# A change to a kernel

A Trainium2 kernel in raw Bass. Each change is traced through the code before it is run; then its result is given, and at the end why.

## The inputs

From the reference program:

~~~python
D_MODEL = 1024
BATCH = 1
SEQ = 1024
DEPTH = 1
D_CONV = 512
CONV_K = 3
N_HEADS = 8
HEAD_DIM = 64
D_ATTN = N_HEADS * HEAD_DIM
N_IDX_HEADS = 8
IDX_DIM = 64
TOPK_MAX = 256
Q_BLOCK = 128
N_BUCKETS = 32
MAX_EXACT = 16
MAX_DISTANCE = 128
D_FF = -(-8 * D_MODEL // (3 * 256)) * 256
EPS = 1e-6
PROJ_SIZES = (
    D_CONV, D_CONV, D_CONV,
    D_ATTN, HEAD_DIM, HEAD_DIM,
    N_IDX_HEADS * IDX_DIM, IDX_DIM,
    N_IDX_HEADS,
    D_MODEL, D_MODEL,
)
N_PROJ = int(sum(PROJ_SIZES))
PROJ_SPLITS = [int(v) for v in np.cumsum(PROJ_SIZES)[:-1]]
DEPTH_2 = 2
N_A = DEPTH_2 // 2
N_B = DEPTH_2 - N_A
EXPAND = 2
A_WIDTH = EXPAND * D_MODEL
POOL_WINDOWS = (2, 4, 8, 16)
N_POOL_GROUPS = len(POOL_WINDOWS)
GROUP_WIDTH = A_WIDTH // N_POOL_GROUPS
N_HEADS_2 = D_MODEL // HEAD_DIM
N_KV_HEADS = max(1, N_HEADS_2 // 8)
GQA_GROUPS = N_HEADS_2 // N_KV_HEADS
B_WIDTH = N_HEADS_2 * HEAD_DIM
WINDOW = 128
BLOCK = 128
NEG_INF = -1e30
_drawn_inputs = setup_inputs
def setup_inputs(seed=0):
    out = dict(first_inputs(seed))
    for name, value in second_inputs(seed + 1).items():
        if name != "x":
            out[name + "_2"] = value
    return out
def setup_inputs(seed=0):
    import zlib
    import numpy as np
    out = dict(_drawn_inputs(seed))
    spreads = {}
    factors = {'b_gate': 8.0,
     'g_ffn': 4.18,
     'g_final': 2.687,
     'norm_g_2': 4.14,
     'ada_b_2': 3.817,
     'a_scale_2': 3.036,
     'kv_norm_g_2': 8.0,
     'kv_ada_b_2': 8.0,
     'b_sinks_2': 37.023,
     'rel_bias_2': 3.197}
    for name, (base, spread) in spreads.items():
        noise = np.random.default_rng([zlib.crc32(name.encode()), seed]).standard_normal(out[name].shape)
        drawn = base * np.exp(spread * noise) if base else spread * noise
        out[name] = __import__('jax').numpy.asarray(drawn.astype(out[name].dtype))
    for name, factor in factors.items():
        out[name] = (out[name] * factor).astype(out[name].dtype)
    return out
~~~

## The kernel

This version passes the check below. Parts that the changes do not touch are left out, as marked.

~~~python
from contextlib import ExitStack
import numpy as np
import concourse.bass as bass
from concourse import mybir
F32 = mybir.dt.float32
FR = mybir.dt.float32r
ALU = mybir.AluOpType
ACT = mybir.ActivationFunctionType
AXX = mybir.AxisListType.X
S = 1024
NT = 8
DFF = 2816
# ... lines 13 to 15 left out
NEG = -1.0e30
# ... lines 17 to 19 left out
V_GMIX, V_GFFN, V_GFIN, V_NORM, V_ADAB, V_KVG, V_KVB, V_SCALE, V_GATE, V_CONV, V_C, V_FIN2 = (
    0, 8, 16, 24, 40, 88, 96, 112, 128, 144, 156, 164)
V_ALL = 172
class Tok:
    __slots__ = ("eng", "idx", "sem", "val", "needed")
    def __init__(self, eng=None, idx=None, sem=None, val=None):
        self.eng, self.idx, self.sem, self.val, self.needed = eng, idx, sem, val, False
class Later:
    def matmul(self, *a, **k):
        return lambda e: e.matmul(*a, **k)
    def transpose(self, *a, **k):
        return lambda e: e.transpose(*a, **k)
    def activation(self, *a, **k):
        return lambda e: e.activation(*a, **k)
    def tensor_tensor(self, *a, **k):
        return lambda e: e.tensor_tensor(*a, **k)
    def scalar_tensor_tensor(self, *a, **k):
        return lambda e: e.scalar_tensor_tensor(*a, **k)
    def tensor_scalar(self, *a, **k):
        return lambda e: e.tensor_scalar(*a, **k)
    def tensor_copy(self, *a, **k):
        return lambda e: e.tensor_copy(*a, **k)
    def reciprocal(self, *a, **k):
        return lambda e: e.reciprocal(*a, **k)
    def memset(self, *a, **k):
        return lambda e: e.memset(*a, **k)
    def affine_select(self, *a, **k):
        return lambda e: e.affine_select(*a, **k)
    def max(self, *a, **k):
        return lambda e: e.max(*a, **k)
    def match_replace(self, *a, **k):
        return lambda e: e.match_replace(*a, **k)
    def tensor_tensor_reduce(self, *a, **k):
        return lambda e: e.tensor_tensor_reduce(*a, **k)
    def tensor_reduce(self, *a, **k):
        return lambda e: e.tensor_reduce(*a, **k)
LATER = Later()
class Queues:
# ... lines 58 to 60 left out
    def op(self, eng, fn, *after):
        fn = fn(LATER)
        t = Tok(eng, len(self.q[eng]))
        self.q[eng].append((fn, flat(after), t, None))
        return t
    def load(self, out, in_, sem, *after, eng="sp"):
        self.dma[sem] = self.dma.get(sem, 0) + 16
        t = Tok(sem=sem, val=self.dma[sem])
        self.q[eng].append((lambda e: e.dma_start(out, in_), flat(after), t, sem))
        return t
    def last(self, *engs):
        return [self.q[e][-1][2] for e in engs if self.q[e]]
    def emit(self, nc, ctx):
# ... lines 74 to 79 left out
        for e, q in self.q.items():
            n = 0
            for _, _, t, sem in q:
                if sem is None and t.needed:
# ... lines 84 to 87 left out
        def run(e, name):
            seen = {}
            for fn, after, t, sem in self.q[name]:
# ... lines 91 to 95 left out
                if sem is not None:
# ... lines 97 to 106 left out
        def _(e):
            run(e, "pe")
        @block.scalar
        def _(e):
            run(e, "act")
        @block.vector
        def _(e):
            run(e, "dve")
        @block.gpsimd
        def _(e):
# ... lines 117 to 127 left out
class Slot:
    def __init__(self, t, name):
        self.t, self.name, self.free = t, name, []
class Ring:
    def __init__(self, slots):
        self.slots, self.n = slots, 0
    def take(self):
        s = self.slots[self.n % len(self.slots)]
        self.n += 1
        return s
class Net:
    def __init__(self, nc, A, out, consts, plan, mem):
        self.nc, self.A, self.out, self.C, self.plan, self.mem = nc, A, out, consts, plan, mem
        self.Q = Queues()
        self.units = []
        self.n_dma = self.n_split = 0
# ... lines 144 to 149 stand in the diff
            self.mem[key] = self.nc.alloc_sbuf_tensor_at(
                name, [parts, cols], dt, offset=BASE + tile * T + off)
        return self.mem[key]
    def main(self, name, i, dt=F32, cols=S, off=0):
        return self.at(name, MAIN + i, cols, dt, off)
    def dram(self, name, shape):
        if name not in self.mem:
            self.mem[name] = self.nc.dram_tensor(name, shape, F32)
        return self.mem[name].ap()
    def setup(self):
        self.raw = [Slot(self.at(f"raw{i}", i), f"raw{i}") for i in range(3)]
        self.wh = [Slot(self.at(f"wh{i}", 3 + i, dt=FR), f"wh{i}") for i in range(3)]
        self.wl = [Slot(self.at(f"wl{i}", 6 + i, dt=FR), f"wl{i}") for i in range(3)]
        self.tmp = Ring([Slot(self.at(f"tmp{i}", 10 + i), f"tmp{i}") for i in range(5)])
        if "ps" not in self.mem:
            self.mem["ps"] = [self.nc.alloc_psum_tensor(f"ps{i}", [128, S], F32) for i in range(4)]
        self.ps = Ring([Slot(t, f"ps{i}") for i, t in enumerate(self.mem["ps"])])
# ... lines 167 to 171 left out
        self.ident = small("ident", 128)
        self.ones = small("ones", 128)
        self.flip = small("flip", 128)
        self.vec = small("vec", V_ALL)
        self.mod = small("mod", 64)
        self.gs = small("gs", 24)
        self.iw = small("iw", 64)
        self.cact = small("cact", 8)
        self.r8 = small("r8", 16)
        self.eps = small("eps", 1)
        self.st = small("st", 128)
        self.m8 = small("m8", 16)
        self.sk = small("sk", 16)
        self.invc = small("invc", 16 * 4)
        assert o[0] <= T, o[0]
        self.oneh = self.at("oneh", 51, 384, parts=32)
# ... lines 188 to 203 stand in the diff
        v, h, lo = raw.t[:, 0:cols], wh.t[:, 0:cols], wl.t[:, 0:cols]
        a = self.Q.op("act", lambda e: e.activation(h, v, ACT.Copy), self.loaded[j], wh.free)
        eng = self.lo_eng
# ... lines 207 to 230 stand in the diff
        return [(lambda t: t[:, 0:nk * n].rearrange("p (k n) -> p k n", k=nk), src)]
    def gemm(self, unit, nk, n, acts, col0=0, m=128):
        wh, wl, toks = unit
        ps = self.ps.take()
        WH = wh.t[:, 0:nk * n].rearrange("p (k n) -> p k n", k=nk)
        WL = wl.t[:, 0:nk * n].rearrange("p (k n) -> p k n", k=nk)
        first = list(toks) + list(ps.free)
        ps.free = []
        for k in range(nk):
            hi, lo, atok = acts[k]
            wk, lk = WH[:, k, col0:col0 + m], WL[:, k, col0:col0 + m]
            seq = [(wk, hi, 0), (wk, hi, 1), (wk, lo, 0), (wk, lo, 1), (lk, hi, 0), (lk, hi, 1)]
            for i, (w, a, h) in enumerate(seq):
                o, r = ps.t[0:m, h * 512:h * 512 + 512], a[:, h * 512:h * 512 + 512]
                t = self.Q.op("pe", lambda e, o=o, w=w, r=r, s=(k == 0 and i < 2), z=(k == nk - 1 and i >= 4):
# ... lines 246 to 252 stand in the diff
                      a, after, free)
        return [a, b]
    def split_ps(self, src, hi, lo, *after, scale=1.0, free=()):
        a = self.Q.op("act", lambda e: e.activation(hi, src, ACT.Copy, scale=scale), after, free)
        b = self.Q.op("dve", lambda e: e.scalar_tensor_tensor(
            out=lo, in0=src, scalar=scale, in1=hi.bitcast(F32), op0=ALU.mult, op1=ALU.subtract), a, free)
        return [a, b]
    def prods(self, o, L, R, first, last, after):
        seq = [(L[0], R[0]), (L[0], R[1]), (L[1], R[0])]
        for i, (a, b) in enumerate(seq):
            t = self.Q.op("pe", lambda e, a=a, b=b, s=(first and i == 0), z=(last and i == 2):
                          e.matmul(o, a, b, start=s, stop=z), after if i == 0 else None)
        return t
    def rstd(self, X, xtok):
        Q = self.Q
# ... lines 268 to 282 left out
        ps = self.ps.take()
# ... lines 284 to 287 left out
        ps.free = []
        a = Q.op("act", lambda e: e.activation(self.r8[:, 0:8], ps.t[:, 0:8], ACT.Sqrt,
                                               bias=self.eps[:, 0:1], scale=1.0 / S), m, Q.last("dve"))
        r = Q.op("dve", lambda e: e.reciprocal(self.r8[:, 8:16], self.r8[:, 0:8]), a)
        ps.free = [a]
# ... lines 293 to 304 left out
        rb.free = []
        acc.free, dg.free = [m], [m2]
        return rb, m2
    def scaled(self, X, xtok, rb, rtok, g, hi, lo, free, shift=None):
        Q, toks = self.Q, []
        for j in range(NT):
            s = self.tmp.take()
            a = Q.op("dve", lambda e, j=j, s=s: e.scalar_tensor_tensor(
                out=s.t[:, :], in0=X[j][:, :], scalar=g(j), in1=rb.t[:, :], op0=ALU.mult, op1=ALU.mult),
                xtok[j], rtok, s.free)
            if shift is not None:
                a2 = Q.op("act", lambda e, j=j, s=s: e.activation(s.t[:, :], s.t[:, :], ACT.Identity,
# ... lines 317 to 323 stand in the diff
        return toks
    def acts(self, hi, lo, toks):
        return [(h, l, t) for h, l, t in zip(hi, lo, toks)]
    def build(self):
        Q, A = self.Q, self.A
        self.loaded, self.ready, self.n_w = {}, {}, 0
        self.setup()
        C = self.C
        c0 = [Q.load(self.ident[:, :], C["ident"], "c"), Q.load(self.flip[:, :], C["flip"], "c"), Q.load(self.oneh[:, :], C["oneh"], "c"),
              Q.load(self.rel[:, 0:8], A["rel_bias"], "c"), Q.load(self.rel[:, 8:24], A["rel_bias_2"], "c"),
# ... lines 334 to 339 left out
        for name, r in rows:
# ... lines 341 to 348 left out
            src = flatv.rearrange("(r p) -> r p", p=128)
# ... lines 350 to 358 left out
        X = [self.main(f"xt{j}", 16 + j) for j in range(NT)]
# ... lines 360 to 362 left out
        ps = self.ps.take()
# ... lines 364 to 366 left out
        vv = Q.op("dve", lambda e: e.tensor_copy(self.vec[:, :], ps.t[:, 0:V_ALL]), tv)
        ps.free = [vv]
        va.free = vb.free = [tv]
        vec = lambda base: (lambda j: self.vec[:, base + j:base + j + 1])
        ca = Q.op("act", lambda e: e.activation(self.cact[:, :], self.vec[:, V_C:V_C + 8], ACT.Silu), vv)
        ps = self.ps.take()
# ... lines 373 to 375 left out
        ps.free = [t]
# ... lines 377 to 380 left out
        hi = [self.main(f"ah{j}", j, FR) for j in range(NT)]
        lo = [self.main(f"al{j}", 8 + j, FR) for j in range(NT)]
# ... lines 383 to 385 left out
        qh = [self.main(f"qh{j}", 16 + j, FR) for j in range(4)]
        ql = [self.main(f"ql{j}", 20 + j, FR) for j in range(4)]
        KE, KO, LE, LO = (self.main(f"kp{i}", 24 + i, FR) for i in range(4))
# ... lines 389 to 392 left out
        ps, t = self.gemm(u, 8, 72, h, m=72)
        t = Q.op("act", lambda e, ps=ps: e.activation(kt[0:72, :], ps.t[0:72, :], ACT.Copy), t, dead)
        ps.free = [t]
        ktt = self.k_pads(kt, kt2, (KE, LE, KO, LO), [t, zz], "swap0", [])
        ps = self.ps.take()
# ... lines 398 to 405 left out
        ps.free = [t]
        iwt = t
        qt = []
# ... lines 409 to 414 left out
        smt = {}
# ... lines 416 to 419 left out
        SM = [SMt[:, off[b]:off[b + 1]] for b in range(NT)]
# ... lines 421 to 457 left out
        for j in range(4):
# ... lines 459 to 481 left out
            t2 = Q.op("act", lambda e, ps=ps, x3=x3: e.activation(x3.t[:, :], ps.t[:, :], ACT.Copy), t, x3.free)
# ... lines 483 to 489 left out
        for j in range(16):
# ... lines 491 to 493 left out
            t = Q.op("act", lambda e, ps=ps, g=g, j=j: e.activation(g.t[:, :], ps.t[:, :], ACT.Sigmoid,
                                                                   bias=vec(V_GATE)(j)), t, g.free, vv)
# ... lines 496 to 499 left out
        ps, t = self.gemm(u, 8, 128, h)
        t = Q.op("act", lambda e, ps=ps: e.activation(kt[:, :], ps.t[:, :], ACT.Copy), t, ktt)
        ps.free = [t]
        kvt = t
        ktt = self.k_pads(kt, kt2, (KE, LE, KO, LO), [t], "swap1", index_done)
        qt = []
        for j in range(4):
            u = self.unit(self.w8(W, C_Q + 128 * j))
            ps, t = self.gemm(u, 8, 128, h)
            s = self.tmp.take()
            t = Q.op("act", lambda e, ps=ps, s=s: e.activation(s.t[:, :], ps.t[:, :], ACT.Copy), t, s.free)
            ps.free = [t]
            t = self.split(s.t[:, :], qh[j][:, :], ql[j][:, :], t, free=index_done)
# ... lines 513 to 530 stand in the diff
        oh = [self.main(f"oh{j}", 8 + j, FR) for j in range(4)]
        ol = [self.main(f"ol{j}", 12 + j, FR) for j in range(4)]
        zz = self.zero_v([(VE, 64), (VLE, 64), (VO, 0), (VLO, 0)], projected)
# ... lines 534 to 601 stand in the diff
        ctk = []
        for j in range(4):
            s = self.tmp.take()
            t = Q.load(s.t[:, :], cv[j * 128:j * 128 + 128, :], "ld_" + s.name, s.free, cvt[j])
            t = self.split(s.t[:, :], ch[j][:, :], cl[j][:, :], t, free=attended)
            s.free = t
            ctk.append(t)
        mtile = [24 + j for j in range(12)] + [0, 1, 2, 3]
        mh = [self.main(f"mh{j}", mtile[j], FR) for j in range(8)]
# ... lines 611 to 613 left out
        for j in range(8):
# ... lines 615 to 621 left out
            t2 = Q.load(s2.t[:, :], gd_[1024 + j * 128:1024 + j * 128 + 128, :], "ld_" + s2.name, s2.free, gt[8 + j])
            t = Q.op("dve", lambda e, s=s, ya=ya: e.tensor_tensor(s.t[:, :], ya.t[:, :], s.t[:, :], ALU.mult), t, ta)
            ya.free = [t]
            t2 = Q.op("dve", lambda e, s2=s2, yb=yb: e.tensor_tensor(s2.t[:, :], yb.t[:, :], s2.t[:, :], ALU.mult), t2, tb)
# ... lines 626 to 634 left out
        X = [self.main(f"X{j}", 8 + j) for j in range(NT)]
# ... lines 636 to 645 left out
        hi = [self.main(f"bh{j}", 16 + j, FR) for j in range(NT)]
        lo = [self.main(f"bl{j}", 24 + j, FR) for j in range(NT)]
        gtile = [32, 33, 34, 35, 0, 1, 2, 3, 4, 5, 6, 7]
        self.G = Ring([Slot((self.main(f"gh{i}", gtile[i], FR), self.main(f"gl{i}", gtile[6 + i], FR)), f"g{i}")
                       for i in range(6)])
        rb, rtok = self.rstd(X, xtok)
        done = Q.last("pe")
        for s in self.G.slots:
# ... lines 654 to 659 stand in the diff
        for gi, gn in enumerate(groups):
            tiles = []
            for i in range(gn):
                f = base + i
                u = self.unit(self.w8(A["w_ffn_gate"][0], 128 * f))
                pg, tg = self.gemm(u, 8, 128, h)
                u = self.unit(self.w8(A["w_ffn_up"][0], 128 * f))
                pu, tu = self.gemm(u, 8, 128, h)
                tiles.append(self.glu(pg, tg, pu, tu))
                if i == 0 and pend is not None:
                    self.down(pend, A["w_ffn_down"][0], X, xtok)
# ... lines 671 to 676 stand in the diff
                out=X[j][:, :], in0=X[j][:, :], scalar=vec(V_GFIN)(j), in1=rb.t[:, :], op0=ALU.mult, op1=ALU.mult),
                xtok[j], rtok)]
        rb.free = xtok[7]
        rb, rtok = self.rstd(X, xtok)
        gs = lambda i: (lambda j: self.gs[:, 8 * i + j:8 * i + j + 1])
        md = lambda c: (lambda j: self.mod[:, c + j:c + j + 1])
        htok = self.scaled(X, xtok, rb, rtok, gs(0), hi, lo, Q.last("pe"), shift=md(0))
        h = self.acts(hi, lo, htok)
        Wi = A["a_w_in_2"][0]
        pend = None
        for g in range(4):
            pt = []
# ... lines 689 to 696 left out
            def gated(i, py, ty, pz, tz):
# ... lines 698 to 700 left out
                sc = vec(V_SCALE)(4 * g + i)
# ... lines 702 to 733 left out
        ps, t = self.gemm(u, 8, 128, h)
        t1 = Q.op("act", lambda e, ps=ps: e.activation(kx0[0:64, :], ps.t[0:64, :], ACT.Copy), t, pooled_done)
        t1 = Q.op("act", lambda e, ps=ps: e.activation(kx1[64:128, :], ps.t[64:128, :], ACT.Copy), t, pooled_done)
        ps.free = [t1]
# ... lines 738 to 740 left out
        ps, t = self.gemm(u, 8, 128, h)
        vtt = Q.op("act", lambda e, ps=ps: e.activation(vt_[:, :], ps.t[:, :], ACT.Copy), t, pooled_done)
        ps.free = [vtt]
# ... lines 744 to 748 left out
        qd = self.dram("qd", [2048, S])
        qdt = []
# ... lines 751 to 761 left out
        qz_done = [Q.last("pe", "dve", "act"), xst, htok]
        KP = [self.main(f"k2p{i}", 16 + i, FR) for i in range(4)]
        VP = [self.main(f"v2p{i}", 20 + i, FR) for i in range(4)]
        T2 = self.main("t2", 24, cols=2048)
        ptb = [(self.main(f"p2h{i}", 26 + i, FR), self.main(f"p2l{i}", 28 + i, FR)) for i in range(2)]
        ptf = [qz_done, qz_done]
        qtile = [30, 31, 35, 0]
        qb = [(self.main(f"q2h{i}", qtile[i], FR), self.main(f"q2l{i}", qtile[2 + i], FR)) for i in range(2)]
        qf = [qz_done, qz_done]
        otile = [5, 1, 2, 3, 6, 7, 8, 9, 10, 11, 12, 13, 14, 15, 32, 4]
        oh = [self.main(f"o2h{j}", otile[j], FR) for j in range(8)]
        ol = [self.main(f"o2l{j}", otile[8 + j], FR) for j in range(8)]
# ... lines 774 to 784 stand in the diff
                    sl = slice(half, half + 64)
                    kpt += self.split(kx[sl, :], H[sl, :], Lw[sl, :], kxt, zz, free=prev, eng="dve")
# ... lines 787 to 878 stand in the diff
        for j in range(8):
            u = self.unit(self.w8(A["b_w_out_2"][0], 128 * j))
            ps, t = self.gemm(u, 8, 128, self.acts(oh, ol, ott))
            xl = Q.load(X[j][:, :], xs[j * 128:j * 128 + 128, :], f"xs{j}", att_done, xst[j])
            t = Q.op("dve", lambda e, ps=ps, j=j: e.scalar_tensor_tensor(
                out=X[j][:, :], in0=ps.t[:, :], scalar=md(40)(j), in1=X[j][:, :], op0=ALU.mult, op1=ALU.add), t, xl)
            ps.free = [t]
            xtok.append([t])
# ... lines 887 to 891 left out
        rb.free = xtok[7]
        for i in range(NT):
            ps = self.ps.take()
            for j in range(NT):
                t = Q.op("pe", lambda e, i=i, j=j, ps=ps: e.transpose(
                    ps.t[:, j * 128:j * 128 + 128], X[j][:, i * 128:i * 128 + 128], self.ident[:, :]), xtok[j], ps.free)
            ps.free = []
            s = self.tmp.take()
            t = Q.op("act" if i % 2 else "dve", (lambda e, s=s, ps=ps: e.activation(s.t[:, :], ps.t[:, :], ACT.Copy)) if i % 2 else
# ... lines 901 to 906 stand in the diff
            ps = self.ps.take()
            for i in range(NT):
                t = self.Q.op("pe", lambda e, i=i, j=j, ps=ps: e.transpose(
                    ps.t[:, i * 128:i * 128 + 128], xn[i][0][:, j * 128:j * 128 + 128], self.ident[:, :]),
                    xn[i][1], ps.free, self.ctok)
            a = self.Q.op("act", lambda e, j=j, ps=ps: e.activation(X[j][:, :], ps.t[:, :], ACT.Copy), t, free)
            ps.free = [a]
            toks.append([a])
# ... lines 915 to 922 left out
    def k_pads(self, kt, kt2, pads, after, sem, free):
        KE, LE, KO, LO = pads
        d = self.Q.load(kt2[64:128, :], kt[0:64, :], sem, after)
# ... lines 926 to 928 left out
    def v_pads(self, src, pads, row, n, after):
        VE, VLE, VO, VLO = pads
        ps = self.ps.take()
# ... lines 932 to 936 left out
        for H, L, c in ((VE, VLE, 0), (VO, VLO, 64)):
# ... lines 938 to 942 left out
        ps.free = [t]
        return out
    def table(self, Tt, gd, h0, sem, after):
        Q = self.Q
        src = bass.AP(gd.tensor, gd.offset + h0 * 384, [[1, 128], [384, 8], [1, 256]])
        t = Q.load(Tt[:, :].rearrange("p (h c) -> p h c", h=8), src, sem, after)
# ... lines 949 to 960 left out
    def logits(self, q, K, b, Wd, after):
        ps = self.ps.take()
        c = slice(b * 128, b * 128 + 128)
        for s0 in range(0, Wd, 512):
            s1 = min(s0 + 512, Wd)
            t = self.prods(ps.t[:, s0:s1], (q[0][:, c], q[1][:, c]), (K[0][:, s0:s1], K[1][:, s0:s1]),
                           True, True, [after, ps.free])
        ps.free = []
        return ps, t
    def glu(self, pg, tg, pu, tu):
        Q = self.Q
        s = self.tmp.take()
        a = Q.op("act", lambda e: e.activation(s.t[:, :], pg.t[:, :], ACT.Silu), tg, s.free)
        pg.free = [a]
        a = Q.op("dve", lambda e: e.tensor_tensor(s.t[:, :], s.t[:, :], pu.t[:, :], ALU.mult), a, tu)
        pu.free = [a]
        g = self.G.take()
        t = self.split(s.t[:, :], g.t[0][:, :], g.t[1][:, :], a, free=g.free)
        s.free = t
        return g, t
    def pooled(self, ps, t, g):
        Q, w = self.Q, 2 << g
        u, a, b = self.tmp.take(), self.tmp.take(), self.tmp.take()
        tu = Q.op("act", lambda e: e.activation(u.t[:, :], ps.t[:, :], ACT.Copy), t, u.free)
        ps.free = [tu]
        src, t = u, tu
# ... lines 987 to 998 left out
        gs = self.G.take()
        t2 = self.split(u.t[:, :], gs.t[0][:, :], gs.t[1][:, :], t, free=gs.free)
        u.free, a.free, b.free = t2, [t], [t]
# ... lines 1002 to 1020 left out
        for g, _ in tiles:
# ... lines 1022 to 1043 left out
def kernel(**inputs):
# ... lines 1045 to 1047 left out
    arrays, A, C = {}, {}, {}
# ... lines 1049 to 1051 left out
        A[name] = nc.dram_tensor(f"in_{name}", a.shape, F32, kind="ExternalInput").ap()
    for name, a in constants().items():
        arrays[f"c_{name}"] = a
        C[name] = nc.dram_tensor(f"c_{name}", a.shape, F32, kind="ExternalInput").ap()
# ... lines 1056 to 1059 left out
~~~

## The check

Each version is built for the chip and then run in the instruction-level simulator with its race detector on. The run must end, and the outputs must be finite and agree with the reference within bounds. A version can fail by a data race, a semaphore race, a deadlock, NaN or inf, wrong values, a read of memory that it has not written, or a refusal by the build. The simulator fills memory that was never written with NaN and refuses most reads of bytes that still belong to an earlier tile.

## Change 1, to the kernel above

~~~diff
--- before.py
+++ after.py
@@ -144,6 +144,7 @@
         self.split_no = 0
         self.lo_eng = "pool"
         self.ahead = 3
+        self.ada_n = None
     def at(self, name, tile, cols=S, dt=F32, off=0, parts=128):
         key = (name, tile, dt)
         if key not in self.mem:
@@ -188,16 +189,14 @@
         self.rel = self.at("rel", 51, 24, off=1536, parts=32)
         self.gb = self.at("gbias", 51, 384, off=2048, parts=32)
     def issue_dma(self, j):
-        parts, kind, _ = self.plan[j]
+        parts, _ = self.plan[j]
         slot = self.raw[j % 3]
         for view, src in parts:
             t = self.Q.load(view(slot.t), src, f"raw{j % 3}", slot.free)
         slot.free = []
         self.loaded[j] = t
     def issue_split(self, j):
-        parts, kind, cols = self.plan[j]
-        if kind == "raw":
-            return
+        _, cols = self.plan[j]
         raw = self.raw[j % 3]
         wh, wl = self.wh[self.n_w % 3], self.wl[self.n_w % 3]
         self.n_w += 1
@@ -207,24 +206,21 @@
         b = self.Q.op(eng, lambda e: e.tensor_tensor(lo, v, h.bitcast(F32), ALU.subtract), a, wl.free)
         wh.free, wl.free, raw.free = [], [], [a, b]
         self.ready[j] = (wh, wl, [a, b])
-    def unit(self, parts, kind="split", cols=S):
-        self.units.append((parts, kind, cols))
+    def unit(self, parts, cols=S):
+        self.units.append((parts, cols))
         i = len(self.units) - 1
         if self.plan is None:
-            return (self.wh[0], self.wl[0], []) if kind == "split" else (self.raw[0], [])
+            return self.wh[0], self.wl[0], []
         while self.n_split < min(i + self.ahead, len(self.plan)) or self.n_dma < min(i + 4, len(self.plan)):
             if self.n_dma < len(self.plan) and self.n_dma < self.n_split + 3:
-                if not (self.plan[self.n_dma - 3][1] == "raw" and self.n_dma - 3 >= i) or self.n_dma < 3:
-                    self.issue_dma(self.n_dma)
-                    self.n_dma += 1
-                    continue
+                self.issue_dma(self.n_dma)
+                self.n_dma += 1
+                continue
             if self.n_split < min(i + self.ahead, self.n_dma):
                 self.issue_split(self.n_split)
                 self.n_split += 1
                 continue
             break
-        if kind == "raw":
-            return self.raw[i % 3], [self.loaded[i]]
         return self.ready[i]
     def w8(self, w, c0, n=128, k0=0, nk=8):
         src = w[k0:k0 + nk * 128, c0:c0 + n].rearrange("(k p) n -> p k n", p=128)
@@ -246,7 +242,38 @@
                               e.matmul(o, w, r, start=s, stop=z), first, atok if i == 0 else None)
                 first = []
         wh.free = wl.free = [t]
+        if self.ada_n is not None and self.ada_n < 64:
+            self.ada_step()
         return ps, t
+    def ada_start(self, bufs, free, ready):
+        self.ada = [Slot(t, f"ada{i}") for i, t in enumerate(bufs)]
+        for s in self.ada:
+            s.free = free
+        self.ada_n, self.ada_ready, self.adal = 0, ready, []
+        for c in range(len(bufs)):
+            self.ada_load(c)
+    def ada_load(self, c):
+        A = self.A
+        w, col = ((A["ada_w_2"][0], c), (A["ada_w_2"][1], c - 24), (A["kv_ada_w_2"], c - 48))[min(c // 24, 2)]
+        s = self.ada[c % len(self.ada)]
+        (view, src), = self.w8(w, 128 * col)
+        self.adal.append(self.Q.load(view(s.t), src, s.name, s.free))
+    def ada_step(self):
+        c = self.ada_n
+        self.ada_n += 1
+        s = self.ada[c % len(self.ada)]
+        ps = self.ps.take()
+        for k in range(8):
+            t = self.Q.op("pe", lambda e: e.matmul(
+                ps.t[:, 0:1], s.t[:, k * 128:k * 128 + 128], self.cact[:, k:k + 1], start=(k == 0), stop=(k == 7)),
+                self.adal[c], ps.free, self.ada_ready)
+        bias = self.vec[:, V_ADAB + c:V_ADAB + c + 1] if c < 48 else self.vec[:, V_KVB + c - 48:V_KVB + c - 47]
+        self.adat = self.Q.op("act", lambda e: e.activation(
+            self.mod[:, c:c + 1], ps.t[:, 0:1], ACT.Identity, bias=bias), t)
+        ps.free = [self.adat]
+        s.free = [t]
+        if c + len(self.ada) < 64:
+            self.ada_load(c + len(self.ada))
     def split(self, src, hi, lo, *after, free=(), eng=None):
         a = self.Q.op("act", lambda e: e.activation(hi, src, ACT.Copy), after, free)
         b = self.Q.op(eng or self.lo_eng, lambda e: e.tensor_tensor(lo, src, hi.bitcast(F32), ALU.subtract),
@@ -317,7 +344,7 @@
                                                                   bias=shift(j)), a)
             else:
                 a2 = a
-            t = self.split(s.t[:, :], hi[j][:, :], lo[j][:, :], a2, free=free)
+            t = self.split(s.t[:, :], hi[j][:, :], lo[j][:, :], a2, free=free, eng="pool" if j % 2 else "dve")
             s.free = t
             toks.append(t)
         rb.free = [a]
@@ -513,18 +540,6 @@
             s.free = t
             qt.append(t)
         projected = Q.last("pe")
-        mp = self.ps.take()
-        col = 0
-        for w, n in ((A["ada_w_2"][0], 24), (A["ada_w_2"][1], 24), (A["kv_ada_w_2"], 16)):
-            for c in range(n):
-                r, rt = self.unit(self.w8(w, 128 * c), kind="raw")
-                for k in range(8):
-                    mt = Q.op("pe", lambda e, r=r, k=k, col=col: e.matmul(
-                        mp.t[:, col:col + 1], r.t[:, k * 128:k * 128 + 128], self.cact[:, k:k + 1],
-                        start=(k == 0), stop=(k == 7)), rt, mp.free, ca)
-                mp.free = []
-                r.free = [mt]
-                col += 1
         VE, VO, VLE, VLO = (self.main(f"vp{i}", i, FR) for i in range(4))
         ptb = [(self.main(f"pth{i}", 4 + i, FR), self.main(f"ptl{i}", 6 + i, FR)) for i in range(2)]
         ptf = [projected, projected]
@@ -534,68 +549,84 @@
         vt = self.v_pads(kt, (VE, VLE, VO, VLO), 64, 64, [kvt, zz])
         T1 = self.main("t1", 34, cols=2048)
         t1t = self.table(T1, gd, 0, "t1", [gst, ktt, vt])
-        mt2 = Q.op("dve", lambda e: e.tensor_tensor(self.mod[:, 0:48], mp.t[:, 0:48], self.vec[:, V_ADAB:V_ADAB + 48],
-                                                    ALU.add), mt, vv)
-        mt2 = Q.op("dve", lambda e: e.tensor_tensor(self.mod[:, 48:64], mp.t[:, 48:64], self.vec[:, V_KVB:V_KVB + 16], ALU.add), mt2)
-        mp.free = [mt2]
-        for i, (sc, gv) in enumerate(((8, V_NORM), (32, V_NORM + 8), (56, V_KVG))):
-            gst_ = Q.op("dve", lambda e, i=i, sc=sc, gv=gv: e.scalar_tensor_tensor(
-                out=self.gs[:, 8 * i:8 * i + 8], in0=self.mod[:, sc:sc + 8], scalar=1.0,
-                in1=self.vec[:, gv:gv + 8], op0=ALU.add, op1=ALU.mult), mt2)
-        self.modtok = [mt2, gst_]
         ott = [[] for _ in range(4)]
-        n = 0
-        for b in range(NT):
+        t1s = []
+        for hd in range(8):
+            t1s.append(Q.op("dve", lambda e: e.tensor_scalar(
+                T1[:, hd * 256:hd * 256 + 256], T1[:, hd * 256:hd * 256 + 256], T1[:, hd * 256:hd * 256 + 1],
+                None, ALU.subtract), t1t))
+        items = [(b, hd) for b in range(NT) for hd in range(8)]
+        st = {}
+        def score(n):
+            b, hd = items[n]
             Wd = (b + 1) * 128
-            for j in range(4):
-                pts = []
-                for odd in range(2):
-                    hd = 2 * j + odd
-                    K = (KO, LO) if odd else (KE, LE)
-                    ps, t = self.logits((qh[j], ql[j]), K, b, Wd, [qt[j], ktt])
-                    L = self.tmp.take()
-                    t1 = T1[:, hd * 256:hd * 256 + 256]
-                    near = min(Wd, 256)
-                    t = Q.op("dve", lambda e, ps=ps, L=L, Wd=Wd, near=near, t1=t1: e.scalar_tensor_tensor(
-                        out=L.t[:, Wd - near:Wd], in0=ps.t[:, Wd - near:Wd], scalar=0.125, in1=t1[:, 256 - near:256],
-                        op0=ALU.mult, op1=ALU.add), t, L.free, t1t)
-                    if Wd > near:
-                        t = Q.op("dve", lambda e, ps=ps, L=L, Wd=Wd, near=near, t1=t1: e.tensor_scalar(
-                            L.t[:, 0:Wd - near], ps.t[:, 0:Wd - near], 0.125, t1[:, 0:1], ALU.mult, ALU.add))
-                    ps.free = [t]
-                    c = (n % 8) * 4
-                    n += 1
-                    mx, nm, sm, rs = (self.st[:, c + i:c + i + 1] for i in range(4))
-                    t = Q.op("dve", lambda e, b=b, L=L, Wd=Wd, mx=mx: e.tensor_tensor_reduce(
-                        L.t[:, 0:Wd], L.t[:, 0:Wd], SM[b], 1.0, -3.0e38, ALU.add, ALU.max, mx), t, smt[b])
-                    t = Q.op("dve", lambda e, mx=mx, nm=nm: e.tensor_scalar(nm, mx, -1.0, None, ALU.mult), t)
-                    t = Q.op("act", lambda e, L=L, Wd=Wd, nm=nm, sm=sm: e.activation(
-                        L.t[:, 0:Wd], L.t[:, 0:Wd], ACT.Exp, bias=nm, accum_out=sm), t)
-                    t = Q.op("dve", lambda e, rs=rs, sm=sm: e.reciprocal(rs, sm), t)
-                    t = Q.op("dve", lambda e, rs=rs, L=L, Wd=Wd: e.tensor_scalar(
-                        L.t[:, 0:Wd], L.t[:, 0:Wd], rs, None, ALU.mult), t)
-                    ps = self.ps.take()
-                    for i in range(b + 1):
-                        t = Q.op("pe", lambda e, i=i, ps=ps, L=L: e.transpose(
-                            ps.t[:, i * 128:i * 128 + 128], L.t[:, i * 128:i * 128 + 128], self.ident[:, :]), t, ps.free)
-                    L.free = [t]
-                    PH, PL = ptb[odd]
-                    t = self.split_ps(ps.t[:, 0:Wd], PH[:, 0:Wd], PL[:, 0:Wd], t, free=ptf[odd])
-                    ps.free = t[1:]
-                    pts.append((PH, PL, t))
-                po = self.ps.take()
-                for odd in range(2):
-                    V = (VO, VLO) if odd else (VE, VLE)
-                    PH, PL, pt = pts[odd]
-                    for i in range(b + 1):
-                        c = slice(i * 128, i * 128 + 128)
-                        t = self.prods(po.t[:, 0:128], (V[0][:, c], V[1][:, c]), (PH[:, c], PL[:, c]),
-                                       odd == 0 and i == 0, odd == 1 and i == b, [pt, po.free, vt])
-                    ptf[odd] = [t]
-                c = slice(b * 128, b * 128 + 128)
-                t = self.split_ps(po.t[:, 0:128], oh[j][:, c], ol[j][:, c], t, free=projected)
-                po.free = t[1:]
-                ott[j] += t
+            K = (KO, LO) if hd % 2 else (KE, LE)
+            j = hd // 2
+            st[n] = self.logits((qh[j], ql[j]), K, b, Wd, [qt[j], ktt])
+        def top(n):
+            b, hd = items[n]
+            Wd = (b + 1) * 128
+            ps, t = st[n]
+            L = self.tmp.take()
+            near = min(Wd, 256)
+            far = Wd - near
+            mf, mx, nm, sm, rs = (self.st[:, (n % 8) * 8 + i:(n % 8) * 8 + i + 1] for i in range(5))
+            if far:
+                f = Q.op("dve", lambda e: e.tensor_tensor_reduce(
+                    L.t[:, 0:far], ps.t[:, 0:far], SM[b][:, 0:far], 0.125, -3.0e38, ALU.add, ALU.max, mf),
+                    t, L.free, smt[b])
+            t = Q.op("dve", lambda e: e.scalar_tensor_tensor(
+                out=L.t[:, far:Wd], in0=ps.t[:, far:Wd], scalar=0.125,
+                in1=T1[:, hd * 256 + 256 - near:hd * 256 + 256], op0=ALU.mult, op1=ALU.add), t, L.free, t1s[hd])
+            ps.free = [t]
+            t = Q.op("dve", lambda e: e.tensor_tensor_reduce(
+                L.t[:, far:Wd], L.t[:, far:Wd], SM[b][:, far:Wd], 1.0, mf if far else -3.0e38,
+                ALU.add, ALU.max, mx), t, smt[b], [f] if far else None)
+            t = Q.op("dve", lambda e: e.tensor_scalar(nm, mx, -1.0, None, ALU.mult), t)
+            t = Q.op("act", lambda e: e.activation(L.t[:, 0:Wd], L.t[:, 0:Wd], ACT.Exp, bias=nm, accum_out=sm), t)
+            st[n] = (L, t, sm, rs)
+        def norm(n):
+            b, hd = items[n]
+            Wd = (b + 1) * 128
+            L, t, sm, rs = st[n]
+            t = Q.op("dve", lambda e: e.reciprocal(rs, sm), t)
+            t = Q.op("act", lambda e: e.activation(L.t[:, 0:Wd], L.t[:, 0:Wd], ACT.Copy, scale=rs), t)
+            st[n] = (L, t)
+        def turn(n):
+            b, hd = items[n]
+            L, t = st[n]
+            ps = self.ps.take()
+            for i in range(b + 1):
+                t = Q.op("pe", lambda e: e.transpose(
+                    ps.t[:, i * 128:i * 128 + 128], L.t[:, i * 128:i * 128 + 128], self.ident[:, :]), t, ps.free)
+            L.free = [t]
+            st[n] = (ps, t)
+        def turned(n):
+            b, hd = items[n]
+            Wd = (b + 1) * 128
+            ps, t = st[n]
+            PH, PL = ptb[hd % 2]
+            t = self.split_ps(ps.t[:, 0:Wd], PH[:, 0:Wd], PL[:, 0:Wd], t, free=ptf[hd % 2])
+            ps.free = t[1:]
+            st[n] = (PH, PL, t)
+        def values(n):
+            b, hd = items[n]
+            if hd % 2 == 0:
+                return
+            po = self.ps.take()
+            for odd in range(2):
+                V = (VO, VLO) if odd else (VE, VLE)
+                PH, PL, pt = st[n - 1 + odd]
+                for i in range(b + 1):
+                    c = slice(i * 128, i * 128 + 128)
+                    t = self.prods(po.t[:, 0:128], (V[0][:, c], V[1][:, c]), (PH[:, c], PL[:, c]),
+                                   odd == 0 and i == 0, odd == 1 and i == b, [pt, po.free, vt])
+                ptf[odd] = [t]
+            c, j = slice(b * 128, b * 128 + 128), hd // 2
+            t = self.split_ps(po.t[:, 0:128], oh[j][:, c], ol[j][:, c], t, free=projected)
+            po.free = t[1:]
+            ott[j] += t
+        self.pipeline(len(items), [(0, score), (3, values), (2, turn), (2, turned), (1, norm), (0, top)])
         attended = Q.last("pe", "dve", "act")
         ch = [self.main(f"ch{j}", 16 + j, FR) for j in range(4)]
         cl = [self.main(f"cl{j}", 20 + j, FR) for j in range(4)]
@@ -654,6 +685,8 @@
             s.free = done
         htok = self.scaled(X, xtok, rb, rtok, vec(V_GFFN), hi, lo, done)
         h = self.acts(hi, lo, htok)
+        self.G.slots = self.G.slots[0:5]
+        self.ada_start([self.main("ada0", 1), self.main("ada1", 7)], done, [ca, vv])
         groups = [4, 4, 4, 4, 4, 2]
         base = 0
         pend = None
@@ -671,6 +704,19 @@
             pend = (base * 128, tiles)
             base += gn
         self.down(pend, A["w_ffn_down"][0], X, xtok)
+        while self.ada_n < 64:
+            self.ada_step()
+        self.ada_n = None
+        for i, (sc, gv) in enumerate(((8, V_NORM), (32, V_NORM + 8), (56, V_KVG))):
+            gst_ = Q.op("dve", lambda e, i=i, sc=sc, gv=gv: e.scalar_tensor_tensor(
+                out=self.gs[:, 8 * i:8 * i + 8], in0=self.mod[:, sc:sc + 8], scalar=1.0,
+                in1=self.vec[:, gv:gv + 8], op0=ALU.add, op1=ALU.mult), self.adat)
+        self.modtok = [self.adat, gst_]
+        last = Q.last("pe")
+        self.G = Ring([Slot((self.main(f"gh{i}", gtile[i], FR), self.main(f"gl{i}", gtile[6 + i], FR)), f"g{i}")
+                       for i in range(6)])
+        for s in self.G.slots:
+            s.free = last
         rb, rtok = self.rstd(X, xtok)
         for j in range(8):
             xtok[j] = [Q.op("dve", lambda e, j=j, rb=rb: e.scalar_tensor_tensor(
@@ -774,11 +820,16 @@
         ott = [[] for _ in range(8)]
         zz = self.zero_pads([(KP[0], 64), (KP[1], 64), (KP[2], 0), (KP[3], 0)], qz_done)
         zv = self.zero_v([(VP[0], 64), (VP[1], 64), (VP[2], 0), (VP[3], 0)], qz_done)
-        n = 0
         prev = qz_done
-        for j in range(8):
+        items = [(j, hb, odd) for j in range(8) for hb in range(2) for odd in range(2)]
+        st, heads, pads = {}, {}, {}
+        def begin(n):
+            j, hb, odd = items[n]
+            if hb or odd:
+                return
             kvh = j // 4
             if j % 4 == 0:
+                prev = qz_done + Q.last("pe", "dve")
                 kx, kxt = ((kx0, [k0t, t1]), (kx1, [k1t, t1]))[kvh]
                 kpt = []
                 for half, (H, Lw) in ((0, (KP[0], KP[1])), (64, (KP[2], KP[3]))):
@@ -787,92 +838,118 @@
                 vpt = self.v_pads(vt_, VP, 64 * kvh, 128, [vtt, zv, prev])
                 t2t = self.table(T2, gd, 8 + 8 * kvh, f"t2{kvh}", [gst, prev])
                 T2v = T2[:, :].rearrange("p (h c) -> p h c", h=8)
-                t2t = Q.op("pool", lambda e, T2v=T2v: e.affine_select(
+                t2t = Q.op("pool", lambda e: e.affine_select(
                     out=T2v, in_=T2v, compare_op=ALU.is_ge, fill=NEG, base=128,
                     pattern=[[0, 8], [-1, 256]], channel_multiplier=1), t2t)
-                t2t = Q.op("pool", lambda e, T2v=T2v: e.affine_select(
+                t2t = Q.op("pool", lambda e: e.affine_select(
                     out=T2v, in_=T2v, compare_op=ALU.is_gt, fill=NEG, base=0,
                     pattern=[[0, 8], [1, 256]], channel_multiplier=-1), t2t)
+                pads[kvh] = (kpt, vpt, t2t)
             s = self.tmp.take()
             t = Q.load(s.t[:, :], qd[j * 128:j * 128 + 128, :], "ld_" + s.name, s.free, qdt[j])
             QH, QL = qb[j % 2]
             qt = self.split(s.t[:, :], QH[:, :], QL[:, :], t, free=qf[j % 2])
             s.free = qt
-            z = self.tmp.take()
-            zt = Q.load(z.t[:, :], qd[1024 + j * 128:1024 + j * 128 + 128, :], "ld_" + z.name, z.free, qdt[8 + j])
-            po = None
-            for hb in range(2):
-                pts = []
-                for odd in range(2):
-                    hl = (2 * j + odd) % 8
-                    K = (KP[2], KP[3]) if odd else (KP[0], KP[1])
-                    ps = self.ps.take()
-                    for i in range(4):
-                        blk = 4 * hb + i
-                        c = slice(blk * 128, blk * 128 + 128)
-                        if blk == 0:
-                            for w in range(2):
-                                t = self.prods(ps.t[:, w * 128:w * 128 + 128], (QH[:, c], QL[:, c]),
-                                               (K[0][:, 0:128], K[1][:, 0:128]), True, True, [qt, kpt, ps.free])
-                        else:
-                            k_ = slice(blk * 128 - 128, blk * 128 + 128)
-                            t = self.prods(ps.t[:, i * 256:i * 256 + 256], (QH[:, c], QL[:, c]),
-                                           (K[0][:, k_], K[1][:, k_]), True, True, [qt, kpt, ps.free])
-                    L = self.tmp.take()
-                    if L is z:
-                        L = self.tmp.take()
-                    L3 = L.t[:, :].rearrange("p (b c) -> p b c", b=4)
-                    t = Q.op("dve", lambda e, ps=ps, L3=L3, hl=hl: e.tensor_tensor(
-                        L3, ps.t[:, :].rearrange("p (b c) -> p b c", b=4),
-                        T2[:, hl * 256:hl * 256 + 256].unsqueeze(1).to_broadcast([128, 4, 256]), ALU.add), t, L.free, t2t)
-                    ps.free = [t]
-                    if hb == 0:
-                        t = Q.op("dve", lambda e, L=L: e.memset(L.t[:, 0:128], NEG), t)
-                    c = (n % 4) * 32
-                    n += 1
-                    mx, mm, sm, es, dn, rd = (self.st[:, c + 4 * i:c + 4 * i + 4] for i in range(6))
-                    sk = self.sk[:, 2 * j + odd:2 * j + odd + 1]
-                    t = Q.op("dve", lambda e, L3=L3, mx=mx: e.tensor_reduce(mx, L3, AXX, ALU.max), t)
-                    t = Q.op("dve", lambda e, mx=mx, mm=mm, sk=sk: e.tensor_scalar(mm, mx, sk, None, ALU.max), t)
-                    t2 = Q.op("dve", lambda e, mm=mm, es=es, sk=sk: e.tensor_scalar(es, mm, -1.0, sk, ALU.mult, ALU.add), t)
-                    t2 = Q.op("act", lambda e, es=es: e.activation(es, es, ACT.Exp), t2)
-                    t = Q.op("pool", lambda e, L3=L3, mm=mm: e.tensor_tensor(
-                        L3, L3, mm.unsqueeze(2).to_broadcast([128, 4, 256]), ALU.subtract), t)
-                    t = Q.op("act", lambda e, L=L: e.activation(L.t[:, :], L.t[:, :], ACT.Exp), t)
-                    t = Q.op("dve", lambda e, L3=L3, sm=sm: e.tensor_reduce(sm, L3, AXX, ALU.add), t)
-                    t = Q.op("dve", lambda e, sm=sm, es=es, dn=dn: e.tensor_tensor(dn, sm, es, ALU.add), t, t2)
-                    t = Q.op("dve", lambda e, dn=dn, rd=rd: e.reciprocal(rd, dn), t)
-                    t = Q.op("pool", lambda e, L3=L3, rd=rd: e.tensor_tensor(
-                        L3, L3, rd.unsqueeze(2).to_broadcast([128, 4, 256]), ALU.mult), t)
-                    ps = self.ps.take()
-                    for i in range(8):
-                        t = Q.op("pe", lambda e, i=i, ps=ps, L=L: e.transpose(
-                            ps.t[:, i * 128:i * 128 + 128], L.t[:, i * 128:i * 128 + 128], self.ident[:, :]), t, ps.free)
-                    L.free = [t]
-                    PH, PL = ptb[odd]
-                    t = self.split_ps(ps.t[:, :], PH[:, :], PL[:, :], t, free=ptf[odd])
-                    ps.free = t[1:]
-                    pts.append((PH, PL, t))
-                po = self.ps.take()
-                for i in range(4):
-                    blk = 4 * hb + i
-                    items = [(odd, w) for odd in range(2) for w in range(2) if not (blk == 0 and w == 0)]
-                    for x, (odd, w) in enumerate(items):
-                        V = (VP[2], VP[3]) if odd else (VP[0], VP[1])
-                        PH, PL, pt = pts[odd]
-                        sv = slice((blk - 1 + w) * 128, (blk + w) * 128)
-                        pc = slice(i * 256 + w * 128, i * 256 + w * 128 + 128)
-                        t = self.prods(po.t[:, i * 128:i * 128 + 128], (V[0][:, sv], V[1][:, sv]), (PH[:, pc], PL[:, pc]),
-                                       x == 0, x == len(items) - 1, [pt, po.free, vpt])
-                ptf = [[t], [t]]
-                hs = slice(hb * 512, hb * 512 + 512)
-                t = Q.op("dve", lambda e, z=z, po=po, hs=hs: e.tensor_tensor(z.t[:, hs], z.t[:, hs], po.t[:, 0:512], ALU.mult), t, zt)
-                po.free = [t]
-                t = self.split(z.t[:, hs], oh[j][:, hs], ol[j][:, hs], t, free=[qz_done, kpt if j == 7 else None])
-                ott[j] += t
-            z.free = t
-            qf[j % 2] = Q.last("pe")
-            prev = Q.last("pe", "dve")
+            heads[j] = (QH, QL, qt)
+        def score(n):
+            j, hb, odd = items[n]
+            QH, QL, qt = heads[j]
+            kpt = pads[j // 4][0]
+            K = (KP[2], KP[3]) if odd else (KP[0], KP[1])
+            ps = self.ps.take()
+            for i in range(4):
+                blk = 4 * hb + i
+                c = slice(blk * 128, blk * 128 + 128)
+                lo_ = max(blk - 1, 0)
+                k_ = slice(lo_ * 128, blk * 128 + 128)
+                o = i * 256 + (128 if blk == 0 else 0)
+                t = self.prods(ps.t[:, o:i * 256 + 256], (QH[:, c], QL[:, c]),
+                               (K[0][:, k_], K[1][:, k_]), True, True, [qt, kpt, ps.free])
+            st[n] = (ps, t)
+            if hb and odd:
+                qf[j % 2] = [t]
+        def top(n):
+            j, hb, odd = items[n]
+            ps, t = st[n]
+            hl = (2 * j + odd) % 8
+            L = self.att.take()
+            c = (n % 4) * 32
+            mm, nm, sm, es, rd = (self.st[:, c + 4 * i:c + 4 * i + 4] for i in range(5))
+            sk = self.sk[:, 2 * j + odd:2 * j + odd + 1]
+            if hb == 0:
+                Q.op("pool", lambda e: e.memset(L.t[:, 0:128], 0.0), L.free)
+            for i in range(4):
+                o = i * 256 + (128 if hb == 0 and i == 0 else 0)
+                e_ = i * 256 + 256
+                tt = Q.op("dve", lambda e: e.tensor_tensor_reduce(
+                    L.t[:, o:e_], ps.t[:, o:e_], T2[:, hl * 256 + o - i * 256:hl * 256 + 256], 1.0, sk,
+                    ALU.add, ALU.max, mm[:, i:i + 1]), t, L.free, pads[j // 4][2])
+            ps.free = [tt]
+            t = Q.op("dve", lambda e: e.tensor_scalar(nm, mm, -1.0, None, ALU.mult), tt)
+            for i in range(4):
+                o = i * 256 + (128 if hb == 0 and i == 0 else 0)
+                e_ = i * 256 + 256
+                t2 = Q.op("act", lambda e: e.activation(L.t[:, o:e_], L.t[:, o:e_], ACT.Exp,
+                                                        bias=nm[:, i:i + 1], accum_out=sm[:, i:i + 1]), t)
+            t = Q.op("act", lambda e: e.activation(es, nm, ACT.Exp, bias=sk), t)
+            st[n] = (L, [t2, t], sm, es, rd)
+        def norm(n):
+            L, t, sm, es, rd = st[n]
+            t = Q.op("dve", lambda e: e.tensor_tensor(sm, sm, es, ALU.add), t)
+            t = Q.op("dve", lambda e: e.reciprocal(rd, sm), t)
+            L3 = L.t[:, :].rearrange("p (b c) -> p b c", b=4)
+            t = Q.op("pool", lambda e: e.tensor_tensor(
+                L3, L3, rd.unsqueeze(2).to_broadcast([128, 4, 256]), ALU.mult), t)
+            st[n] = (L, t)
+        def turn(n):
+            L, t = st[n]
+            ps = self.ps.take()
+            for i in range(8):
+                t = Q.op("pe", lambda e: e.transpose(
+                    ps.t[:, i * 128:i * 128 + 128], L.t[:, i * 128:i * 128 + 128], self.ident[:, :]), t, ps.free)
+            L.free = [t]
+            st[n] = (ps, t)
+        def turned(n):
+            odd = items[n][2]
+            ps, t = st[n]
+            PH, PL = ptb[odd]
+            t = self.split_ps(ps.t[:, :], PH[:, :], PL[:, :], t, free=ptf[odd])
+            ps.free = t[1:]
+            st[n] = (PH, PL, t)
+        def values(n):
+            j, hb, odd = items[n]
+            if not odd:
+                return
+            po = self.ps.take()
+            vpt = pads[j // 4][1]
+            for i in range(4):
+                blk = 4 * hb + i
+                terms = [(odd, w) for odd in range(2) for w in range(2) if not (blk == 0 and w == 0)]
+                for x, (odd, w) in enumerate(terms):
+                    V = (VP[2], VP[3]) if odd else (VP[0], VP[1])
+                    PH, PL, pt = st[n - 1 + odd]
+                    sv = slice((blk - 1 + w) * 128, (blk + w) * 128)
+                    pc = slice(i * 256 + w * 128, i * 256 + w * 128 + 128)
+                    t = self.prods(po.t[:, i * 128:i * 128 + 128], (V[0][:, sv], V[1][:, sv]), (PH[:, pc], PL[:, pc]),
+                                   x == 0, x == len(terms) - 1, [pt, po.free, vpt])
+            ptf[0] = ptf[1] = [t]
+            hs = slice(hb * 512, hb * 512 + 512)
+            if hb == 0:
+                z = self.tmp.take()
+                zt = Q.load(z.t[:, :], qd[1024 + j * 128:1024 + j * 128 + 128, :], "ld_" + z.name, z.free, qdt[8 + j])
+                heads["z"] = (z, zt)
+            z, zt = heads["z"]
+            t = Q.op("dve", lambda e: e.tensor_tensor(z.t[:, hs], z.t[:, hs], po.t[:, 0:512], ALU.mult), t, zt)
+            po.free = [t]
+            t = self.split(z.t[:, hs], oh[j][:, hs], ol[j][:, hs], t, free=[qz_done, pads[1][0] if j == 7 else None])
+            ott[j] += t
+            z.free = (z.free if hb else []) + t
+        self.att = Ring(self.tmp.slots[0:3])
+        self.tmp = Ring(self.tmp.slots[3:5])
+        for kv in (0, 4):
+            n0 = 4 * kv
+            self.pipeline(16, [(0, begin), (0, score), (3, values), (2, turn), (2, turned), (1, norm), (0, top)], n0)
+        self.tmp = Ring(self.att.slots + self.tmp.slots)
         att_done = Q.last("pe", "dve", "act", "pool")
         X = [self.main(f"Y{j}", 16 + j) for j in range(NT)]
         xtok = []
@@ -901,6 +978,11 @@
                      (lambda e, s=s, ps=ps: e.tensor_copy(s.t[:, :], ps.t[:, :])), t, s.free)
             ps.free = [t]
             s.free = [Q.load(self.out[0, i * 128:(i + 1) * 128, :], s.t[:, :], "st_" + s.name, t)]
+    def pipeline(self, n, stages, n0=0):
+        for s in range(n + max(lag for lag, _ in stages)):
+            for lag, f in stages:
+                if 0 <= s - lag < n:
+                    f(n0 + s - lag)
     def transposed(self, xn, X, free):
         toks = []
         for j in range(NT):
~~~

### Trace

1. The hunks, in order.
 - `__init__`: adds `ada_n = None`.
 - `issue_dma`/`issue_split`/`unit`: the "raw" kind goes and plan entries become pairs.
 - `gemm` and the `ada_*` methods: 64 modulation columns are computed one per later gemm, through buffers `ada0`/`ada1` (semaphores of those names) and one PSUM slot each.
 - `scaled`: lo halves alternate between DVE and Pool.
 - Attention 1: the modulation block goes, T1 is shifted, six pipelined stages.
 - FFN: G is cut to 5 slots, `ada_start`, flush, `gs`, G rebuilt.
 - Attention 2: pipelined, tmp divided into 3 (`att`) plus 2, Pool memset of `L[:,0:128]`.
 - `pipeline` is added.

2. Closures. Many lambdas drop their `L=L` defaults. Do they bind late? `op` runs `fn = fn(LATER)` at the call, so the operands are evaluated there. Closed.

3. Weight units. Unit i drives splits up to i+2 and loads up to i+4. `wh[n_w % 3]` for i+2 is the slot of i-1, whose `wh.free = wl.free = [t]` was set by gemm i-1. With no raw unit, raw slot j%3 is always released by its split. In the plan pass `unit` returns `self.wh[0], self.wl[0], []`, which matches the unpacking in `gemm`. Closed.

4. Ada buffers. Main tiles 1 and 7 are `gtile[5]` and `gtile[11]`, that is G slot 5, which `self.G.slots[0:5]` drops before any take. `s.free = done` is the guard that G slot had. Loads 0 and 1 are issued at start; step c uses buffer c%2, sets `s.free = [t]`, and load c+2 waits on that. Only one load per semaphore is in flight, so no partial increments mix. Column 47 reads `ada_w_2[1]` at 23; column 48 reads `kv_ada_w_2` at 0; column 63 reads it at 15.

5. Could SP block in a cycle? Load c+2 waits for PE step c, behind gemm i. Step c needs load c, already queued, and gemm i needs raw loads queued by `unit(i)` or earlier. Every wait points backwards. Closed.

6. PSUM during ada. For one glu: pg takes slot 0, ada 1, pu 2, ada 3, then glu frees 0 and 2. The held slots are never retaken. Each pair of 2 KiB banks has one owner. Every ada column starts with `start=(k == 0)`. N=1 with fp32 operands repeats the shape of the removed matmul.

7. Do five G slots suffice? Group 0 takes 0 to 3; group 1's first tile takes 4; then `down` consumes group 0. The next tiles take 0, 1, 2, and group 2's first takes 3. Five live at most. How `down` frees them is in left-out lines, around `for g, _ in tiles:`.

8. Are `mod` and `gs` ready? ACT writes mod, then the three `gst_` ops wait `self.adat`, the last ACT step. `rstd`'s ACT op waits `Q.last("dve")`, and DVE's reciprocal waits that op, so `scaled` reads both settled. 64 steps are certain because of `while self.ada_n < 64`. The rebuilt G waits `Q.last("pe")`, behind all readers of tiles 1 and 7.

9. `scaled`: the even lo halves on DVE subtract SBUF operands, a form `k_pads`-type splits already use through `eng="dve"`; tokens go into `s.free`. Closed.

10. T1 shift. `T1[:, hd*256]` is the scalar of an operation that overwrites that column. The scalar is a per-partition [P,1] operand, converted on load by the Trainium skill's scalar-operand page; the skill does not give an explicit in-place rule. Subtracting a per-row constant leaves softmax unchanged, and the old far part added exactly that column, so the far bias becomes 0. Values hold.

11. Attention 1, n=0: Wd=128, far=0, and the reduce starts from -3.0e38. n=32: b=4, Wd=640, near=256, far=384; `f` covers 0:384 into mf and the next reduce starts from mf, with `[f]` awaited. n=63: Wd=1024, far=768. A far mask scaled or not by 0.125 is still hugely negative. An AP as the start value is the new operand form: mf and sk are [128,1] fp32, legal as pointer scalars, though the builder's signature is not printed. Each reduce has one PSUM input.

12. Stage order. At step s: score(s), values(s-3), turn(s-2), turned(s-2), norm(s-1), top(s). For odd n, values(n) at step n+3 reads ptb[0] from n-1 and ptb[1] from n; turned(n+1) rewrites ptb[0] later in that step, behind `ptf[odd] = [t]`. Each PSUM slot taken in a step is released in it. L(n) is freed at n+2 and retaken at n+5. Statistics use (n%8)*8+4, at most 60 of 128 columns. rs(n), read by ACT, is rewritten at n+8 only after DVE waits a later ACT Exp. Closed.

13. Attention 2 ring. The two tmp slots go begin0=a, begin1=b, z0=a, begin2=b, z1=a, begin3=b, z2=a, z3=b, begin4=a. z stays held from values(4j+1) to values(4j+3), steps 4j+4 to 4j+6, with no other take of that slot. `qf` is set in score(4j+3), before begin(j+2). The second pipeline call starts with the first drained, and `prev` takes the last PE and DVE tokens before KP, VP and T2 are rewritten.

14. Block 0: o=128, T2 slice 128:256, K columns 0:128. Values skip (blk 0, w 0). mm includes sk as the start value, es=exp(sk-mm), and sm adds es. Same mathematics as before. Columns 0:128 of L are zeroed, so the Pool multiply and the transposes read written bytes.

15. That memset: `Q.op("pool", lambda e: e.memset(L.t[:, 0:128], 0.0), L.free)` keeps no token. Does the multiply in norm wait for it? norm waits `reciprocal` on DVE, and no DVE op between the two observes a Pool token later than the memset: turn(n-1) waits norm(n-1), queued before it. So only Pool program order separates write and read. The Trainium skill's GPSIMD page warns of a read of partitions that a different core wrote; both operations here cover the same partitions, core k its own 16, and each core starts N+1 after its own share of N. The stale case is therefore absent. PE waits on the multiply's token. How the detector counts this is not printed, so a risk remains.

16. Other reuse: rd, read by Pool at norm(n), is rewritten by DVE at norm(n+4); Pool to PE turn(n) to ACT to DVE turned(n) at step n+2 orders it. L(n) returns at n+3 after `L.free = [t]` at n+2.

17. Weighing: no cycle, no slot overlap, no unwritten read and no wrong formula was found. The riskiest new access is the unawaited Pool memset before the Pool multiply, ordered per core by equal partitions; second is the AP start value of `tensor_tensor_reduce`. The forecast is a pass, with a data race at the memset as the likeliest failure.

Verdict before the run: it passes the check (chance of passing: 69 in 100).

### Result

The version failed with a data race.

~~~text
RaceCondition: Single-core race (core 0)
READ(tmp0_58) without proper synchronization with prior op WRITE(tmp0_58) which is Pool instruction #343, but this READ is only synchronized with Pool instructions through #342.
Prior Instruction I-22879 :  PL Memset wait:S[d_st_tmp0]>=112 out=[dt.float32@tmp0_58_set:[[1024, 128], [1, 128]]] mode=Const constant=0 
Current Instruction I-22881 :  PL TensorTensor wait:S[s_dve]>=1258 out=[dt.float32@tmp0_58_set:[[1024, 128], [1, 1024]]] in=[dt.float32@tmp0_58_set:[[1024, 128], [1, 1024]], dt.float32@st_73_set+16:[[128, 128], [1, 4], [0, 256]]] op=AluOpType.mult  update:S[s_pool]++1
~~~

## Trying a fix

Step 15 found this fault: Pool memset #343 writes `L.t[:, 0:128]` in tmp0_58 without keeping a token, and the multiply I-22881 waits only S[s_dve]>=1258, hence "through #342". The repair must hand that token to the multiply.

~~~diff
--- before.py
+++ after.py
@@ -877,6 +877,7 @@
             mm, nm, sm, es, rd = (self.st[:, c + 4 * i:c + 4 * i + 4] for i in range(5))
             sk = self.sk[:, 2 * j + odd:2 * j + odd + 1]
+            zm = None
             if hb == 0:
-                Q.op("pool", lambda e: e.memset(L.t[:, 0:128], 0.0), L.free)
+                zm = Q.op("pool", lambda e: e.memset(L.t[:, 0:128], 0.0), L.free)
             for i in range(4):
                 o = i * 256 + (128 if hb == 0 and i == 0 else 0)
@@ -893,12 +894,12 @@
                                                         bias=nm[:, i:i + 1], accum_out=sm[:, i:i + 1]), t)
             t = Q.op("act", lambda e: e.activation(es, nm, ACT.Exp, bias=sk), t)
-            st[n] = (L, [t2, t], sm, es, rd)
+            st[n] = (L, [t2, t], sm, es, rd, zm)
         def norm(n):
-            L, t, sm, es, rd = st[n]
+            L, t, sm, es, rd, zm = st[n]
             t = Q.op("dve", lambda e: e.tensor_tensor(sm, sm, es, ALU.add), t)
             t = Q.op("dve", lambda e: e.reciprocal(rd, sm), t)
             L3 = L.t[:, :].rearrange("p (b c) -> p b c", b=4)
             t = Q.op("pool", lambda e: e.tensor_tensor(
-                L3, L3, rd.unsqueeze(2).to_broadcast([128, 4, 256]), ALU.mult), t)
+                L3, L3, rd.unsqueeze(2).to_broadcast([128, 4, 256]), ALU.mult), t, zm)
             st[n] = (L, t)
         def turn(n):
~~~

The memset now yields a token that `norm` gives to the multiply, so the multiply waits for its completion. The memset stands earlier in the Pool queue, so no cycle arises, and the None for `hb == 1` follows the form that `prods` already passes. No memory is added. What remains is a fault in the rest of attention 2, above all at the second pipeline call, which the run had not reached. Chance of passing: 86 in 100.

The patched version passed the check.

The pass confirms that giving the memset's token to the multiply removes the race, and that attention 2, the second pipeline call included, holds under this check; the patched version was not run on a chip. That `run` turns a token of the same queue into a semaphore wait rests on left-out lines; the pass bears it out. The patch cures the fault and gives up only the freedom to start the multiply before the memset completes. Another place to mend, which was not run, is the memset itself, issued on DVE with its token chained.

## Why change 1 failed

The deciding rule is the message's: under this check, program order on Pool does not order a write before a read. A token that is waited for gives a real semaphore path. Before the change, the memset of the same columns ran on DVE and its token `t` was chained into the later steps, so every access that followed was ordered behind it.

On a chip: both operands cover the same 128 partitions. The GPSIMD page describes stale reads of partitions a different core wrote in the preceding Pool instruction, while the hazard of two cores on the same 16 partitions is a settled fact for trn2. Whether these full-width operands meet it was not run, so harm is unclear.

The trace in hindsight. Step 15 found the exact pair, established that the token is kept nowhere and that "only Pool program order separates write and read", then answered it with "The stale case is therefore absent", leaving only that "a risk remains". It let a per-core argument about the chip outweigh the open question of what the race detector would accept, though the check includes that detector. The printed code gave the warning: the second `affine_select` on `T2v` waits for the token of the first, Pool after Pool on the same bytes, before the change and after it.

Step 17 ranked this as the likeliest failure, yet forecast a pass. Its second risk, the AP start value, stands in the patched version too and is no fault in the simulator.

Step 11 has a slip that does not bear on the failure: "Each reduce has one PSUM input" holds for the far reduce `f`, but the near reduce reads `L.t` and `SM[b]`, both in SBUF.

To carry over. When a change adds a Pool write whose token is dropped, look for a later Pool access to the same bytes and require a semaphore path from the write to it or an explicit drain between them; under this race detector, queue order on Pool does not count.
